# A change to a kernel

A Trainium2 kernel in Tile. Each change is traced through the code before it is run; then its result is given, and at the end why.

## The inputs

From the reference program:

~~~python
D_MODEL = 1024
BATCH = 1
SEQ = 1024
DEPTH = 1
DEC_BATCH = 1
DEC_SEQ = 32
PAST_LEN = 512
CHUNK = 64
N_META = 16
Q_BLOCK = 128
SB_HEADS = 8
SB_HEAD_DIM = 64
SB_WIDTH = SB_HEADS * SB_HEAD_DIM
HG_HEADS = 4
HG_HEAD_DIM = 128
HG_WIDTH = HG_HEADS * HG_HEAD_DIM
D_FF = 2816
EPS = 1e-6
IN_SPLITS = [SB_WIDTH, SB_WIDTH, SB_WIDTH, HG_WIDTH, HG_WIDTH, HG_WIDTH, HG_WIDTH, D_MODEL, D_MODEL]
N_IN = sum(IN_SPLITS)
kernel_name = 'streaming_stickbreak_hgrn2_macaron'
_drawn_inputs = setup_inputs
def setup_inputs(seed: int = 0) -> dict:
    key = jax.random.key(seed)
    ks = jax.random.split(key, 32)
    nrm = lambda k, s, sc: jax.random.normal(k, s, jnp.float32) * sc
    gain = lambda k, s: 1.0 + 0.02 * jax.random.normal(k, s, jnp.float32)
    L_cache = N_META + PAST_LEN
    return {
        'x_prompt': nrm(ks[0], (BATCH, SEQ, D_MODEL), 1.0),
        'x_sample': nrm(ks[1], (DEC_BATCH, DEC_SEQ, D_MODEL), 1.0),
        'cache_sb_k': nrm(ks[2], (DEPTH, DEC_BATCH, L_cache, SB_HEADS, SB_HEAD_DIM), 1.0),
        'cache_sb_v': nrm(ks[3], (DEPTH, DEC_BATCH, L_cache, SB_HEADS, SB_HEAD_DIM), 1.0),
        'state_hgrn': nrm(ks[4], (DEPTH, DEC_BATCH, HG_HEADS, HG_HEAD_DIM, HG_HEAD_DIM), 0.5),
        'meta_tokens': nrm(ks[5], (N_META, D_MODEL), 1.0),
        'ffn1_norm': gain(ks[6], (DEPTH, D_MODEL)),
        'ffn1_w_gate': nrm(ks[7], (DEPTH, D_MODEL, D_FF), D_MODEL ** -0.5),
        'ffn1_w_up': nrm(ks[8], (DEPTH, D_MODEL, D_FF), D_MODEL ** -0.5),
        'ffn1_w_down': nrm(ks[9], (DEPTH, D_FF, D_MODEL), D_FF ** -0.5),
        'mix_norm': gain(ks[10], (DEPTH, D_MODEL)),
        'w_in': nrm(ks[11], (DEPTH, D_MODEL, N_IN), D_MODEL ** -0.5),
        'b_gate': nrm(ks[12], (DEPTH, 2 * D_MODEL), 0.02),
        'hg_lb_logits': nrm(ks[13], (DEPTH + 1, HG_WIDTH), 0.1),
        'hg_out_norm': gain(ks[14], (DEPTH, HG_WIDTH)),
        'w_branch_a': nrm(ks[15], (DEPTH, SB_WIDTH, D_MODEL), SB_WIDTH ** -0.5),
        'w_branch_b': nrm(ks[16], (DEPTH, HG_WIDTH, D_MODEL), HG_WIDTH ** -0.5),
        'w_out': nrm(ks[17], (DEPTH, D_MODEL, D_MODEL), D_MODEL ** -0.5),
        'ffn2_norm': gain(ks[18], (DEPTH, D_MODEL)),
        'ffn2_w_gate': nrm(ks[19], (DEPTH, D_MODEL, D_FF), D_MODEL ** -0.5),
        'ffn2_w_up': nrm(ks[20], (DEPTH, D_MODEL, D_FF), D_MODEL ** -0.5),
        'ffn2_w_down': nrm(ks[21], (DEPTH, D_FF, D_MODEL), D_FF ** -0.5),
        'final_norm': gain(ks[22], (D_MODEL,)),
    }
def setup_inputs(seed=0):
    import zlib
    import numpy as np
    out = dict(_drawn_inputs(seed))
    spreads = {}
    factors = {'ffn1_norm': 5.47,
     'b_gate': 22.554,
     'hg_out_norm': 64.0,
     'ffn2_norm': 8.0,
     'final_norm': 7.965,
     'cache_sb_k': 8.0,
     'cache_sb_v': 6.738}
    for name, (base, spread) in spreads.items():
        noise = np.random.default_rng([zlib.crc32(name.encode()), seed]).standard_normal(out[name].shape)
        drawn = base * np.exp(spread * noise) if base else spread * noise
        out[name] = __import__('jax').numpy.asarray(drawn.astype(out[name].dtype))
    for name, factor in factors.items():
        out[name] = (out[name] * factor).astype(out[name].dtype)
    return out
~~~

## The kernel

This version passes the check below. Parts that the changes do not touch are left out, as marked.

~~~python
from contextlib import ExitStack
import numpy as np
import concourse.bass as bass
import concourse.tile as tile
from concourse import mybir
from concourse._compat import with_exitstack
F32 = mybir.dt.float32
F32R = mybir.dt.float32r
BF16 = mybir.dt.bfloat16
AF = mybir.ActivationFunctionType
ALU = mybir.AluOpType
AX = mybir.AxisListType
P = 128
D = 1024
KC = D // P
N_META = 16
SEQ = 1024
NS = 32
T = N_META + SEQ + NS
SAMP0 = N_META + SEQ
TT = ((0, 400), (400, 384), (784, 288))
TD = ((16, 384), (400, 384), (784, 288))
TW = 400
QW = T // 4
QW2 = (T - N_META) // 4
SLOTS = (3, 3, 2)
PLACES = ((0, 0, 0), (1, 0, 0), (1, 1, 0), (0, 1, 0), (0, 0, 1), (1, 0, 1), (1, 1, 1), (0, 1, 1))
NAMES = ("B11", "T3", "B21", "T2", "T4", "T1", "B22")
D_FF = 2816
FC = D_FF // P
# ... lines 31 to 39 left out
GW = 384
LEVELS = (64, 32, 16, 8, 4, 2, 1)
NF = len(LEVELS) - 1
def _constants():
    ident = np.eye(P, dtype=np.float32)
    ones = np.ones((P, P), np.float32)
# ... lines 46 to 51 left out
        same = (s[:, None] // (2 * L)) == (s[None, :] // (2 * L))
# ... lines 53 to 55 left out
    masks.append(np.eye(BL, dtype=np.float32))
    masks = np.tile(np.stack(masks, 1).reshape(BL, NF * BL), (4, 1))
    return np.ascontiguousarray(
        np.concatenate([ident, ones, causal, sample, masks], 1))
C_ID, C_ON, C_CA, C_SM, C_HG, C_END = 0, 128, 256, 384, 416, 416 + NF * BL
BANKS = {"mm": 2, "z": 4, "tr": 1, "o": 1}
def rev(ap):
    last = ap.ap[-1]
    return bass.AP(ap.tensor, ap.offset + (last[1] - 1) * last[0],
                   [list(x) for x in ap.ap[:-1]] + [[-last[0], last[1]]])
@with_exitstack
def tile_encoder_step(ctx, tc, x_prompt, x_sample, cache_k, cache_v, state_hgrn, meta_tokens,
                      ffn1_norm, ffn1_w_gate, ffn1_w_up, ffn1_w_down, mix_norm, w_in, b_gate,
                      hg_lb_logits, hg_out_norm, w_branch_a, w_branch_b, w_out,
                      ffn2_norm, ffn2_w_gate, ffn2_w_up, ffn2_w_down, final_norm, const,
                      y_prompt, y_sample, o_pk, o_pv, o_phg, o_sk, o_sv, o_shg):
    nc = tc.nc
    V, A, G = nc.vector, nc.scalar, nc.gpsimd
    class InOrder:
        on, last = False, None
        def queue(self, made):
            if self.on:
                if self.last is not None:
                    tc.add_manual_dep(made.ins, self.last.name, order, reason="order")
                self.last = made.ins
            return made
        def matmul(self, *args, **more):
            return self.queue(nc.tensor.matmul(*args, **more))
        def transpose(self, *args, **more):
            return self.queue(nc.tensor.transpose(*args, **more))
    PE = InOrder()
    table = {"set": None, "used": []}
    order = mybir.DependencyInfo(mybir.DependencyClass.NoSync, mybir.DependencyReason.DATA)
    def functions(name):
        load = A.preload_act_table_set(name).ins
# ... lines 91 to 93 left out
    def act(out, in_, func, **more):
        i = A.activation(out, in_, func, **more).ins
        tc.add_manual_dep(i, table["set"].name, order, reason="table")
        table["used"].append(i)
    base = ctx.enter_context(tc.tile_pool(name="base", bufs=1))
    wp = ctx.enter_context(tc.tile_pool(name="wp", bufs=3))
    banks = {}
    def psum(kind):
        if "pool" in banks:
            banks.pop("pool").__exit__(None, None, None)
# ... lines 104 to 106 left out
    dram = ctx.enter_context(tc.tile_pool(name="dram", bufs=1, space=bass.MemoryType.DRAM))
    psum("singles")
    rot = [0]
    def bank(tag=None, rotate=False):
        if rotate:
            tag = ("mm", "z", "mm", "z", "tr", "z", "o", "z")[rot[0] % 8]
            rot[0] += 1
        return banks["of"].tile([P, 512], F32, tag=tag, name=f"ps_{tag}", bufs=BANKS[tag])
    def two_banks(tag):
        return banks["of"].tile([P, 2, 512], F32, tag=tag, name=tag, bufs=2 if tag == "pu" else 1)
# ... lines 117 to 123 left out
    ones = cst[:, C_ON:C_ON + P]
    gains = base.tile([P, 3, KC], F32, name="gains")
    nc.gpsimd.dma_start(gains[:, 0, :], ffn1_norm[0].rearrange("(k p) -> p k", p=P))
# ... lines 127 to 133 left out
    class Wide:
        def __init__(self, tag, dt):
            self.tiles = [base.tile([P, KC, max(n, SLOTS[j] * QW // 2)], dt, tag=f"{tag}{j}", name=f"{tag}{j}")
                          for j, (_, n) in enumerate(TT)]
        def __getitem__(self, key):
            p, k, s = key
            for tile_, (t0, n) in zip(self.tiles, TT):
# ... lines 141 to 144 left out
    def weights(parts, own=None):
        raw = wp.tile([P, D], F32, tag="raw", name="raw", bufs=2)
        n = 0
        for src, k in parts:
            m = src.shape[-1]
            dst = raw[:, n:n + k * m]
            if k > 1:
                nc.sync.dma_start(dst.rearrange("p (k m) -> p k m", k=k),
                                  src.rearrange("(k p) m -> p k m", p=P))
            else:
                nc.sync.dma_start(dst, src)
            n += k * m
        if own is None:
            hi = wp.tile([P, D], F32R, tag="whi", name="whi")
            lo = wp.tile([P, D], F32R, tag="wlo", name="wlo")
        else:
            hi, lo = own()
        A.activation(hi, raw, AF.Copy)
        V.tensor_tensor(lo, raw, hi.bitcast(F32), op=ALU.subtract)
        return hi, lo
    mark = [None]
    def products(ps, n, terms):
        last = len(terms) - 1
        for j, (wh, wl, xh, xl) in enumerate(terms):
            PE.matmul(ps[:, :n], wh, xh, start=(j == 0), stop=False)
            PE.matmul(ps[:, :n], wh, xl, start=False, stop=False)
            mark[0] = PE.matmul(ps[:, :n], wl, xh, start=False, stop=(j == last)).ins
    def ktile(w, k):
        return w[:, k * P:(k + 1) * P]
    def split(dst_h, dst_l, src):
        A.activation(dst_h, src, AF.Copy)
        V.tensor_tensor(dst_l, src, dst_h.bitcast(F32), op=ALU.subtract)
    width = [TW]
    homes = {"junk": ("ms", 1), "diag": ("ys", 1)}
    def temp(pool, tag, bufs=2):
        tag, bufs = homes.get(tag, (tag, bufs))
        return pool.tile([P, width[0]], F32, tag=tag, name=f"t_{tag}", bufs=bufs)
    def normalise(pool, srcs, xh, xl, j, R, t0, n):
        s = slice(t0, t0 + n)
        for k in range(KC):
            g = gains[:, j, k:k + 1]
            A.activation(xh[:, k, s], srcs[k], AF.Copy, scale=g)
            V.scalar_tensor_tensor(xl[:, k, s], srcs[k], g, xh[:, k, s].bitcast(F32),
                                   op0=ALU.mult, op1=ALU.subtract)
        tots = []
        for first, last, eng in ((0, 5, G), (5, KC, V)):
            tot = temp(pool, "ys" if tots else "ms", 1)
            A.activation(tot[:, :n], srcs[first], AF.Square)
            for k in range(first + 1, last):
                sq = temp(pool, "sq")
                A.activation(sq[:, :n], srcs[k], AF.Square)
                eng.tensor_tensor(tot[:, :n], tot[:, :n], sq[:, :n], op=ALU.add)
            tots.append(tot)
        def finish():
            ps = bank(rotate=True)
            PE.matmul(ps[:, :n], ones, tots[0][:, :n], start=True, stop=False)
            PE.matmul(ps[:, :n], ones, tots[1][:, :n], start=False, stop=True)
# ... lines 202 to 210 stand in the diff
        y = pool.tile([P, width[0]], F32, tag="ys", name="ys", bufs=1)[:, :n]
        A.activation(ms, ps[:, :n], AF.Identity, scale=1.0 / D, bias=epsb)
        act(y, ms, AF.Ln)
        act(y, y, AF.Exp, scale=-0.5)
        eng.tensor_tensor(ms, ms, y, op=ALU.mult)
        eng.tensor_tensor(ms, ms, y, op=ALU.mult)
        eng.tensor_scalar(ms, ms, -0.5, 1.5, op0=ALU.mult, op1=ALU.add)
        eng.tensor_tensor(R[:, s], y, ms, op=ALU.mult)
    def chunks(acc, t0, n):
        return [acc[:, k, t0:t0 + n] for k in range(KC)]
    def silu(out, in_):
        if table["name"] != "silu_and_others":
            functions("silu_and_others")
        act(out, in_, AF.Silu)
    x1_dram = dram.tile([P, KC, T], F32, name="x1_dram")
    gate_dram = dram.tile([16, P, T], F32, name="gate_dram")
    x0_dram = dram.tile([P, KC, T], F32, name="x0_dram")
    x2_dram = dram.tile([P, KC, T], F32, name="x2_dram")
    mid_dram = [dram.tile([FC // 2, P, 2, 7, 2, qw], F32, name=f"mid{j}_dram") for j, qw in enumerate((QW, QW2))]
    bg = base.tile([P, 16], F32, name="bg")
    hgn = base.tile([P, HG], F32, name="hgn")
    lg = base.tile([P, 2, HG], F32, name="lg")
    def constants():
        nc.sync.dma_start(cst2, const[:, C_CA:])
        for j, g in ((1, mix_norm), (2, ffn2_norm)):
            nc.sync.dma_start(gains[:, j, :], g[0].rearrange("(k p) -> p k", p=P))
        nc.sync.dma_start(bg, b_gate[0].rearrange("(k p) -> p k", p=P))
# ... lines 238 to 240 left out
    def slots(tag, j, dt, n=None, qw=QW):
        n = SLOTS[j] if n is None else n
        return base.tile([P, n, 4, qw], dt, tag=f"{tag}{j}", name=f"{tag}{j}s")
    def product(ps, w, x, first):
        wh, wl = w
        xh, xl = x
        n = xh.shape[-1]
        for k in range(4):
            for j, (a, b) in enumerate(((wh, xh), (wh, xl), (wl, xh))):
                mark[0] = PE.matmul(ps[:, :n], ktile(a, k), b[:, k, :], start=(first and k == 0 and j == 0),
                                    stop=(k == 3 and j == 2), skip_group_check=True).ins
    class Seven:
        def __init__(self, pool, t0, qw, w_gate, w_up, mids, tags, homes):
            self.pool, self.t0, self.qw, self.w_gate, self.w_up, self.tags = pool, t0, qw, w_gate, w_up, tags
            self.mids, self.homes = mids, homes
            self.B, self.X, self.ahead = {}, {}, {}
            self.gs, self.later, self.groups = [], [], 0
            self.stages = ["R", "st", "s", "s", "R", "st", "s"]
        def tile(self, name, shape, dt=F32):
            tag, bufs = self.tags[name]
            return self.pool.tile(shape, dt, tag=tag, name=name, bufs=bufs)
        def where(self, g, th, b):
            c = self.t0 + (2 * b + th) * self.qw
            return g[:, c:c + self.qw]
        def send(self, i, gs):
            def part(c, th):
                return gs[c][:, self.t0:].rearrange("p (b t n) -> p b t n", b=2, t=2)[:, :, th]
            def away(name, v, left=None, right=None):
                def work():
                    if left is not None:
                        V.tensor_tensor(v, left, right, op=ALU.subtract)
                    at = self.stages.pop(0) if i == FC // 2 - 1 else ("R", "st")[len(self.later) % 2]
                    shape = [P, 2, 2, self.qw]
                    if at == "R":
                        st = base.tile(shape, F32R, tag="R", name="st")
                    elif at == "st":
                        st = self.pool.tile(shape, F32R, tag="st", name="st", bufs=1)
                    else:
                        st = self.tile(at, shape, F32R)
                    split(st[:, :, 0], st[:, :, 1], v)
                    nc.gpsimd.dma_start(self.mids[i, :, :, NAMES.index(name)], st.bitcast(F32))
                self.later.append(work)
            b11, b12, b21, b22 = (part(c, th) for c in range(2) for th in range(2))
            away("B11", b11)
            away("T1", b11, b12, b11)
            away("B21", b21)
            away("T3", b12, b22, b12)
            away("B22", b22)
            away("T2", b22, b22, b11)
            away("T4", b21, b21, b22)
        def tick(self):
            self.groups += 1
            if self.later and self.groups % 2:
# ... lines 294 to 303 stand in the diff
                b, th = divmod(q, 2)
                pss = []
                for wh, wl in (gw, uw):
                    ps = bank(rotate=True)
                    for kh in range(2):
# ... lines 309 to 314 stand in the diff
            self.gs.append(g)
            if len(self.gs) == 2:
                self.send(0, self.gs)
        def spare(self):
            return [self.tile("raw2", [P, D], F32R) for _ in range(2)]
        def hilo(self, raw, n):
            h = wp.tile([P, D], F32R, tag="whi", name="whi")
            l = wp.tile([P, D], F32R, tag="wlo", name="wlo")
            split(h[:, :n], l[:, :n], raw)
            return [(h[:, x:x + 512], l[:, x:x + 512]) for x in range(0, n, 512)]
        def unit(self, w, i, gs, gate):
            qw, where, hilo, X = self.qw, self.where, self.hilo, self.X
            raws = []
            for x in range(2):
                raw = self.tile("raw2", [P, D]) if x else wp.tile([P, D], F32, tag="raw", name="raw", bufs=2)
                c = 2 * i + x
                nc.sync.dma_start(raw.rearrange("p (k m) -> p k m", k=KC),
                                  w[0][:, c * P:(c + 1) * P].rearrange("(k p) m -> p k m", p=P))
                raws.append(raw)
            a11, a12, a21, a22 = (r[:, x:x + 512] for r in raws for x in (0, 512))
            A11, A12 = hilo(raws[0], D)
            sa = self.tile("S", [P, D])
            s2, s1 = sa[:, :512], sa[:, 512:]
            V.tensor_tensor(s1, a21, a22, op=ALU.add)
# ... lines 339 to 345 left out
            def out(c, th, b, part, ps):
                to = where(gs[c], th, b)
                if gate:
                    if part is not None:
                        V.tensor_tensor(to, part, ps[:, :qw], op=ALU.add)
                    silu(to, ps[:, :qw] if part is None else to)
                else:
                    if part is not None:
                        V.tensor_tensor(part, part, ps[:, :qw], op=ALU.add)
                    V.tensor_tensor(to, ps[:, :qw] if part is None else part, to, op=ALU.mult)
            parts = [self.tile("s", [P, 4, qw]) for b in range(2)]
            x, y, z = {}, {}, {}
            def first(b):
                x[b] = bank(rotate=True)
                product(x[b], A11, X["B11", b], True)
                A.activation(parts[b][:, 0], x[b][:, :qw], AF.Copy)
            def second(b):
                z[b] = bank(rotate=True)
# ... lines 364 to 368 left out
            def fourth(b):
                y[b] = bank(rotate=True)
# ... lines 371 to 381 left out
            steps = first, second, third, fourth, fifth, sixth, seventh
# ... lines 383 to 391 left out
        def rest(self):
            for i in range(1, FC // 2):
                gs = [self.tile("g", [P, T]) for _ in range(2)]
                self.unit(self.w_gate, i, gs, True)
                self.unit(self.w_up, i, gs, False)
                while self.later:
                    self.later.pop(0)()
                self.send(i, gs)
        class Home:
            def __init__(self, ff, i):
                self.ff, self.i, self.at = ff, i, {}
            def load(self, b):
                ff, j = self.ff, self.i % 3
                tag, n = ((("xh0", 6), ("xh1", 6)), (("xl0", 6), ("xl1", 6)), (("xh2", 4), ("xl2", 4)))[j][b]
                t = base.tile([P, n, 2, ff.qw], F32R, tag=tag, name=f"u_{tag}")
                nc.sync.dma_start(t.bitcast(F32), ff.mids[self.i, :, b, 0:n])
                for x in range(n):
                    self.at[NAMES[x], b] = t[:, x]
            def load_rest(self):
                ff, j = self.ff, self.i % 3
                x = 6 if j < 2 else 4
                for tag, bufs in ff.homes[j]:
                    t = ff.pool.tile([P, 2, 2, ff.qw], F32R, tag=tag, name=f"u_{tag}", bufs=bufs)
                    nc.sync.dma_start(t.bitcast(F32), ff.mids[self.i, :, :, x])
# ... lines 416 to 424 left out
        def lanes(self, w, which, own=None):
            raw = wp.tile([P, D], F32, tag="raw", name="raw", bufs=2)
# ... lines 427 to 432 left out
            else:
                for l, (k, m) in enumerate(which):
# ... lines 435 to 438 left out
            ah, al = [self.tile(own[0] if own else "g", [P, 3, 2, P], F32R) for _ in range(2)]
            split(ah[:, 0], al[:, 0], a11)
            split(ah[:, 1], al[:, 1], a12)
            split(ah[:, 2], al[:, 2], a22)
            s = self.tile("S", [P, 4, 2, P])
            V.tensor_tensor(s[:, 2], a21, a22, op=ALU.add)
# ... lines 445 to 447 left out
            if own and own[1]:
                sh, sl = [self.tile(own[1], [P, 4, 2, P], F32R) for _ in range(2)]
            else:
                sh = wp.tile([P, 4, 2, P], F32R, tag="whi", name="whi")
                sl = wp.tile([P, 4, 2, P], F32R, tag="wlo", name="wlo")
            split(sh, sl, s)
            out = {name: (ah[:, x], al[:, x]) for x, name in enumerate(("A11", "A12", "A22"))}
            out.update({name: (sh[:, x], sl[:, x]) for x, name in enumerate(("S3", "S2", "S1", "S4"))})
            return out
        def down(self, w, resid, final, after, early):
            qw, last = self.qw, FC // 2 - 1
            accs = [slots("acc", j, F32, None, qw) for j in range(3)]
            self.acc = acc = [accs[m // 3][:, m % 3] for m in range(KC)]
            begun = set()
            class Job:
                def __init__(job, units, mp, b=None):
                    job.units, job.mp, job.b, job.done = units, mp, b, None
                def tile(job, tag):
                    return two_banks(tag) if job.b is None else bank("o" if tag == "pf" else "z")
                def at(job, ps):
                    return ps[:, :, :qw] if job.b is None else ps[:, :qw]
                def product(job, ps, a, x, first):
                    for b in range(2) if job.b is None else (job.b,):
                        to = ps[:, b, :qw] if job.b is None else ps[:, :qw]
                        for u, (unit, W, lane) in enumerate(job.units):
                            (wh, wl), v = W[a], unit.at[x, b]
                            for j, (p, q) in enumerate(((wh, 0), (wh, 1), (wl, 0))):
                                mark[0] = PE.matmul(to, p[:, lane], v[:, q], start=(first and u == 0 and j == 0),
                                                    stop=(u == len(job.units) - 1 and j == 2),
                                                    skip_group_check=True).ins
# ... lines 478 to 512 left out
            def run(jobs):
# ... lines 514 to 519 left out
                before = None
                for job in jobs:
# ... lines 522 to 534 left out
                    before = job
# ... lines 536 to 557 left out
            ahead = self.lanes(w, ((0, 0), (1, 0)), ("raw2", None))
# ... lines 559 to 592 left out
    with tc.tile_pool(name="f1", bufs=2) as pool:
        ff = Seven(pool, 0, QW, ffn1_w_gate, ffn1_w_up, mid_dram[0],
                   dict(g=("g", 4), s=("s", 2), S=("S", 2), raw2=("raw2", 2)),
                   ((("xe2", 1),), (("xe3", 1),), (("xe0", 1), ("xe1", 1), ("st", 1))))
        B, X = ff.B, ff.X
        def f32s(tag, bufs=2):
# ... lines 599 to 622 left out
        R = base.tile([P, T], F32, tag="R", name="R")
        functions("silu_and_others")
        def scales(tiles):
# ... lines 626 to 628 left out
            for j, xt in enumerate(tiles):
                for h in range(2):
                    junk = temp(pool, "junk")
                    A.activation(junk.bitcast(BF16)[:, :512], xt[:, h * 512:(h + 1) * 512], AF.Square,
                                 accum_out=ss[:, h, j:j + 1])
            ms, y, r1 = ss[:, 0, :m], ss[:, 1, :m], ss[:, 2, :m]
# ... lines 635 to 653 left out
        hi, lo = ([slots(tag, j, F32R) for j in range(3)] for tag in ("xh", "xl"))
        def kept(x):
            return hi[x // 3][:, x % 3], lo[x // 3][:, x % 3]
        B.update({key: kept(x) for x, key in enumerate(PLACES)})
        plain = [slots("acc", j, F32, 3) for j in range(2)]
        last = [extra(j, F32) for j in range(2)]
        def value(kh, th, b):
            return last[b] if (kh, th) == (1, 0) else plain[b][:, {(0, 0): 0, (0, 1): 1, (1, 1): 2}[kh, th]]
        def columns(q):
            b, th = divmod(q, 2)
# ... lines 664 to 678 left out
        def sums(b):
# ... lines 680 to 682 left out
            if b == 0:
                free = slots("acc", 2, F32R)
# ... lines 685 to 692 left out
            free = slots("acc", b, F32R)
# ... lines 694 to 723 left out
        homes.update(sq=("S", 2))
        def early1():
            fed["w"] = weights([(w_in[0][:, COL_ZF:COL_ZF + P], KC)])
        def after1(b):
            if "R" not in fed:
                fed.update(xh=big("xh", F32R), xl=big("xl", F32R), R=base.tile([P, T], F32, tag="R", name="R"))
# ... lines 730 to 736 left out
        waiting.pop(0)()
# ... lines 738 to 740 left out
        xh, xl, R = xh1, xl1, R1
        def project(col, evac, tiles=TT):
            project_all([(col, evac)], tiles)
        def project_all(units, tiles=TT, rotate=False, between=None, ahead=()):
            ws = list(ahead) + [weights([(w_in[0][:, col:col + P], KC)]) for col, _ in units[len(ahead):]]
# ... lines 746 to 761 left out
        def zf_unit(h):
            def evac(ps, t0, n):
# ... lines 764 to 766 left out
                if not waiting:
# ... lines 768 to 773 left out
        PE.on = True
        project_all([zf_unit(h) for h in range(3)], TT, True, lambda: waiting and waiting.pop(0)(),
                    [fed["w"]])
        PE.on, PE.last = False, None
# ... lines 778 to 789 left out
    with tc.tile_pool(name="hg", bufs=1) as pool:
# ... lines 791 to 848 left out
        def decays(f, kg, q, r0, wr, wf):
# ... lines 850 to 859 left out
            ms = [m]
# ... lines 861 to 898 left out
            last = None
# ... lines 900 to 903 left out
            if wr > wf:
# ... lines 905 to 910 left out
                last = by_block[32][:, wf // 32:wf // 32 + 1]
# ... lines 912 to 915 left out
        for h in range(HG):
            qs, ivs, ims = heads.pop(h)
            S = None
            for g, (t0, n) in enumerate(TT):
# ... lines 920 to 931 left out
                ms, qe, kd, total = decays(f, kg, q, r0, wr, wf)
# ... lines 933 to 1013 left out
                sq = pool.tile([P, GW], F32, tag="gst", name="sq", bufs=2)
# ... lines 1015 to 1034 left out
    with tc.tile_pool(name="at", bufs=1) as pool:
# ... lines 1036 to 1042 left out
        def fine(p):
            out = []
            for name in "qk":
                out.append([pool.tile([P, SEQ], F32R, tag=name + x, name=name + x) for x in "hl"])
# ... lines 1047 to 1051 left out
        def weigh(parts, n, carry):
# ... lines 1053 to 1063 left out
            one = oneb[:rows, 0:1].to_broadcast([rows, n])
# ... lines 1065 to 1068 left out
        def flip(at, rows, cols, tag="tr"):
# ... lines 1070 to 1082 left out
        class Whole:
            def __init__(self, p, i, k0, k1, carry, group):
                self.p, self.i, self.k0, self.k1, self.carry, self.group = p, i, k0, k1, carry, group
                self.n = k1 - k0
                self.diag = k1 == P * (i + 1)
                self.cols = [(c, P) for c in range(0, self.n, P)]
# ... lines 1089 to 1124 left out
        class Ends:
            rows = slice(0, 2 * NS)
            def __init__(self, p, k0, k1, carry, group):
                self.p, self.k0, self.k1, self.carry, self.group = p, k0, k1, carry, group
                self.n = k1 - k0
                self.cols = [(c, min(P, self.n)) for c in range(0, self.n, P)]
# ... lines 1131 to 1158 left out
        class Cached:
            n = 256
            def __init__(self, p, both):
                self.p, self.both = p, both
            def scores(self):
                p = self.p
                kc = pool.tile([P, 5, P], F32, tag="raw", name="kc", bufs=3)
# ... lines 1166 to 1188 left out
            def flips(self):
# ... lines 1190 to 1206 left out
                if p % 2 == 1:
                    a1, carry = weigh([(slice(0, P), zs[:, 512:560])], 48, None)
                    a0, _ = weigh([(slice(0, P), zs[:, 0:512])], 512, carry)
# ... lines 1210 to 1213 left out
        class Sample:
            n = 256
            def __init__(self, p, both):
                self.p, self.both = p, both
            def scores(self):
                pass
            def flips(self):
                a1, a0 = self.both["at"]
                self.T = (flip(a1, P, [(0, N_META), (N_META, NS)]),
                          flip(a0, P, [(c, P) for c in range(0, 512, P)], "z"))
            def values(self):
                po = bank("o")
                T1, T0 = self.T
                for x in range(2):
                    pp_, vc_, vs_ = self.p + x, self.both["vc"][x], self.both["vs"][x]
                    oc = x * NS
                    for e in range(2):
                        rs = slice(e * HD, (e + 1) * HD)
# ... lines 1232 to 1234 left out
                        PE.matmul(out, vc_[:N_META, 4, rs], T1[:N_META, r0:r0 + 32], start=False, stop=False)
# ... lines 1236 to 1239 left out
        def projected(p, name):
            f = pool.tile([P, T], F32, tag="raw", name="raw", bufs=3)
# ... lines 1242 to 1245 left out
            def done():
                kept = samp.setdefault(p, {})
                if name != "v":
                    raws.setdefault(p, {})[name], kept[name] = f, keep(f, p, name)
# ... lines 1250 to 1253 left out
                kept["v"] = vs
                return rows_out(p, f, o_pv, o_sv, vt, vs)
            return col + p * P, evac, TT, done
        def gate(j):
            return gate_spec(pool, j) + (TD, lambda: [])
        def rows_out(p, src, dp, ds, vt, vs):
            hs = slice(2 * p, 2 * p + 2)
            kt = [None]
            def block(g):
                ps = bank("mm")
                for j in range(4):
                    c = g * 512 + j * P
                    PE.transpose(ps[:, j * P:(j + 1) * P], src[:, c:c + P], ident)
                if vt is not None:
                    dst = vt[:, 4 * g:4 * g + 4, :]
                else:
                    dst = pool.tile([P, 4, P], F32, tag="kt", name="kt", bufs=1)
                A.activation(dst, ps.rearrange("p (j c) -> p j c", c=P), AF.Copy)
                r0 = g * 512
                for e in range(2):
                    nc.sync.dma_start(
                        dp[0, 0, r0:r0 + 512, 2 * p + e, :].rearrange("(j r) c -> r j c", r=P),
                        dst[:, :, e * HD:(e + 1) * HD])
            def ends_():
                ps = bank("mm")
                PE.transpose(ps[:N_META, :P], src[:, SEQ:SAMP0], ident)
                PE.transpose(ps[:NS, P:2 * P], src[:, SAMP0:SAMP0 + NS], ident)
                if vt is not None:
                    dm, dsm = vt[:N_META, 8, :], vs
                else:
                    dm = pool.tile([N_META, P], F32, tag="gst", name="km", bufs=2)
                    dsm = pool.tile([NS, P], F32, tag="gst", name="ks", bufs=2)
                V.tensor_copy(dm, ps[:N_META, :P])
# ... lines 1287 to 1289 left out
            return [lambda: block(0), lambda: block(1), ends_]
        def stream(makers):
            specs = {}
            def ready(j):
                if j < len(makers) and j not in specs:
                    spec = makers[j]()
                    specs[j] = spec, weights([(w_in[0][:, spec[0]:spec[0] + P], KC)])
            ready(0)
            for j in range(len(makers)):
                (_, evac, tiles, done), (wh, wl) = specs.pop(j)
                for x, (t0, n) in enumerate(tiles):
                    ps = bank("mm")
                    products(ps, n, [(ktile(wh, k), ktile(wl, k), xh[:, k, t0:t0 + n], xl[:, k, t0:t0 + n])
                                     for k in range(KC)])
# ... lines 1304 to 1306 left out
                    yield done() if x == len(tiles) - 1 else []
        def pair_units(p):
            return [lambda name=name: projected(p, name) for name in "vkq"]
        def run_chunk(source, late):
            for work in next(source):
                late.append(work)
        pieces = []
        for p in range(4):
            carry, group = [None], {}
            pieces += [Ends(p, k0, k1, carry, group) for k0, k1 in ((SEQ, SAMP0), (512, SEQ), (0, 512))]
            for i in range(8):
# ... lines 1318 to 1320 left out
                pieces += [Whole(p, i, k0, k1, carry, group) for k0, k1 in ([(0, n)] if i < 4 else [(512, n), (0, 512)])]
        both = [{"vc": [], "vs": []} for _ in range(2)]
        pieces += [Cached(p, both[p // 2]) for p in range(4)] + [Sample(2 * x, both[x]) for x in range(2)]
        late = []
        first = stream(pair_units(0))
        for _ in range(9):
            run_chunk(first, late)
        todo = [12, 12, 12, 3 * (len(units) - 4), 3]
        gates = [lambda j=j: gate(j) for j in units]
        fill = stream([u for p in range(1, 4) for u in pair_units(p) + [gates.pop(0)]] + gates)
        PE.on = True
        while late:
            late.pop(0)()
        stages = [[x for x in pieces if getattr(x, "p", 0) == p and isinstance(x, (Whole, Ends))] for p in range(4)]
        stages.append(pieces[-6:])
        share = {}
        for count, stage in zip(todo, stages):
# ... lines 1338 to 1343 left out
        AHEAD = 2
        for x in pieces[:AHEAD]:
            x.scores()
        for s in range(len(pieces) + 1):
            if s:
                pieces[s - 1].values()
            if s < len(pieces):
                pieces[s].flips()
                if s + AHEAD < len(pieces):
                    pieces[s + AHEAD].scores()
                if late:
                    late.pop(0)()
                for _ in range(share[id(pieces[s])]):
                    run_chunk(fill, late)
        PE.on = False
    oh, ol = big("xh", F32R), big("xl", F32R)
    for t0, n in TD:
        for k in range(KC):
            split(oh[:, k, t0:t0 + n], ol[:, k, t0:t0 + n], oab[:, k, t0:t0 + n])
    width[0] = GW
    with tc.tile_pool(name="f2", bufs=2) as pool:
# ... lines 1365 to 1432 stand in the diff
            def less(out, kh, th, other, oh=None):
                cuts = sorted({x for q in (2 * b, 2 * b + 1) for c, _, w in pieces(q) for x in (c, c + w)})
                def at(kh, th, c, w):
                    t = N_META + (2 * b + th) * QW2 + c
                    return acc[:, 4 * kh:4 * kh + 4, t:t + w]
                for c, e in zip(cuts, cuts[1:]):
                    o = other[:, :, c:e] if oh is None else at(other, oh, c, e - c)
                    V.tensor_tensor(out[:, :, c:e], at(kh, th, c, e - c), o, op=ALU.subtract)
            def extra():
                return pool.tile([P, 4, QW2], F32R, tag="mh", name="xe", bufs=4)
            t1, t2 = f32s("S"), f32s("S")
            less(t1, 0, 1, 0, 0)
            if b == 0:
                X["T1", b] = extra(), extra()
                split(*X["T1", b], t1)
            less(t2, 1, 1, t1)
            if b == 0:
                X["T2", b] = extra(), extra()
                split(*X["T2", b], t2)
            t4 = f32s("s")
            less(t4, 1, 0, t2)
            if b == 0:
                t3 = f32s("S")
                less(t3, 1, 1, 0, 1)
                free = slots("acc", 0, F32R, None, QW2)
                X["T3", b] = free[:, 0], free[:, 1]
                X["spare"] = free[:, 2]
            else:
                t3 = ff.tile("g", [P, 4, QW2])
                less(t3, 1, 1, 0, 1)
                free = slots("acc", 1, F32R, None, QW2)
                X["T1", b] = X["spare"], free[:, 0]
                X["T2", b] = free[:, 1], free[:, 2]
                free = slots("acc", 2, F32R, None, QW2)
                X["T3", b] = free[:, 0], free[:, 1]
                split(*X["T1", b], t1)
# ... lines 1469 to 1508 stand in the diff
        for b in range(2):
            X["T4", b] = B[0, 1, b]
            split(*X["T4", b], t4s[b])
            X["B11", b], X["B21", b], X["B22", b] = B[0, 0, b], B[1, 0, b], B[1, 1, b]
        ff.rest()
        found = []
        def after2(half):
            if not found:
                found.append(base.tile([P, D], F32, tag="R", name="gfin"))
                nc.sync.dma_start(found[0], final_norm[None, :].to_broadcast([P, D]))
            gfin, = found
            acc = [a.rearrange("p q n -> p (q n)") for a in ff.acc]
            def rows(j):
                c0, r = (j * P, P) if j < 8 else (SEQ, NS)
                yt = pool.tile([P, D], F32, tag="gb", name="yt")
                ss = pool.tile([P, 2], F32, tag="ss", name="ss")
                junk = temp(pool, "junk").bitcast(BF16)[:, :512]
                pss = []
                for hf in range(2):
                    ps = bank(rotate=True) if half else bank(("mm", "mm", "tr")[rot[0] % 3])
                    rot[0] += not half
                    for k in range(4):
                        PE.transpose(ps[:r, k * P:(k + 1) * P], acc[4 * hf + k][:, c0:c0 + r], ident)
                    A.activation(junk[:r], ps[:r], AF.Square, accum_out=ss[:r, hf:hf + 1])
                    pss.append(ps)
                rs = pool.tile([P, 1], F32, tag="rs", name="rs")
                V.tensor_tensor(rs[:r], ss[:r, 0:1], ss[:r, 1:2], op=ALU.add)
                act(rs[:r], rs[:r], AF.Sqrt, scale=1.0 / D, bias=epsb[:r])
                V.reciprocal(rs[:r], rs[:r])
                for hf in range(2):
                    cs = slice(hf * 512, (hf + 1) * 512)
                    V.scalar_tensor_tensor(yt[:r, cs], pss[hf][:r], rs[:r], gfin[:r, cs],
# ... lines 1541 to 1546 left out
        ff.down(ffn2_w_down, x2_dram, "sqrt_and_others", after2, None)
    psum(None)
_INS = ["x_prompt", "x_sample", "cache_sb_k", "cache_sb_v", "state_hgrn", "meta_tokens",
        "ffn1_norm", "ffn1_w_gate", "ffn1_w_up", "ffn1_w_down", "mix_norm", "w_in", "b_gate",
        "hg_lb_logits", "hg_out_norm", "w_branch_a", "w_branch_b", "w_out",
        "ffn2_norm", "ffn2_w_gate", "ffn2_w_up", "ffn2_w_down", "final_norm"]
_OUTS = [(1, SEQ, D), (1, NS, D), (1, 1, N_META + SEQ, SB_HEADS, HD), (1, 1, N_META + SEQ, SB_HEADS, HD),
         (1, 1, HG, P, P), (1, 1, NS, SB_HEADS, HD), (1, 1, NS, SB_HEADS, HD), (1, 1, HG, P, P)]
def kernel(**inputs):
# ... lines 1556 to 1559 left out
    for name in _INS + ["const"]:
        a = _constants() if name == "const" else np.ascontiguousarray(inputs[name])
        arrays[f"in_{name}_dram"] = a
        args.append(nc.dram_tensor(f"in_{name}_dram", a.shape, mybir.dt.from_np(a.dtype), kind="ExternalInput").ap())
    for i, shape in enumerate(_OUTS):
        args.append(nc.dram_tensor(f"out_{i}_dram", shape, F32, kind="ExternalOutput").ap())
# ... lines 1566 to 1569 left out
~~~

## The check

Each version is built for the chip and then run in the instruction-level simulator with its race detector on. The run must end, and the outputs must be finite and agree with the reference within bounds. A version can fail by a data race, a semaphore race, a deadlock, NaN or inf, wrong values, a read of memory that it has not written, or a refusal by the build. The simulator fills memory that was never written with NaN and refuses most reads of bytes that still belong to an earlier tile. Tile gives a tile its slot at its first write; tiles of one tag take their slots in the order in which the code first writes them, while other ready work may be reordered; a deadlock over slots is found when the kernel is built.

## Change 1, to the kernel above

~~~diff
--- before.py
+++ after.py
@@ -202,9 +202,6 @@
             scale_rows(pool, ps, R, t0, n)
         waiting.append(finish)
     waiting = []
-    def finish_one():
-        while waiting:
-            waiting.pop(0)()
     def scale_rows(pool, ps, R, t0, n, eng=G):
         s = slice(t0, t0 + n)
         ms = pool.tile([P, width[0]], F32, tag="ms", name="ms", bufs=1)[:, :n]
@@ -294,10 +291,9 @@
                 self.later.pop(0)()
         def block(self, w, c):
             return weights([(w[0][:, c * P:(c + 1) * P], KC)])
-        def plain(self, c, before=lambda q: None, after=lambda q: None):
+        def plain(self, c, before=lambda q: None, after=lambda q: None, amid=lambda q: None):
             qw, where = self.qw, self.where
-            gw = self.ahead.pop(c) if c in self.ahead else self.block(self.w_gate, c)
-            uw = self.block(self.w_up, c)
+            gw, uw = self.ahead.pop(c, None) or [self.block(w, c) for w in (self.w_gate, self.w_up)]
             g = self.tile("g", [P, T])
             for q in range(4):
                 before(q)
@@ -309,6 +305,8 @@
                         ks = slice(kh * 512, (kh + 1) * 512)
                         product(ps, (wh[:, ks], wl[:, ks]), self.B[kh, th, b], kh == 0)
                     pss.append(ps)
+                    if len(pss) == 1:
+                        amid(q)
                 after(q)
                 silu(where(g, th, b), pss[0][:, :qw])
                 V.tensor_tensor(where(g, th, b), pss[1][:, :qw], where(g, th, b), op=ALU.mult)
@@ -1365,68 +1363,66 @@
         acc = big("acc", F32)
         for t0, n in TD:
             nc.sync.dma_start(acc[:, :, t0:t0 + n], x1_dram[:, :, t0:t0 + n])
-        def merge(m):
-            wh, wl = weights([(w_branch_a[0][:, m * P:(m + 1) * P], 4), (w_branch_b[0][:, m * P:(m + 1) * P], 4)])
-            mh = pool.tile([P, T], F32R, tag="mh", name="mh", bufs=4)
-            ml = pool.tile([P, T], F32R, tag="ml", name="ml", bufs=4)
-            ga = pool.tile([P, T], F32, tag="ga", name="ga")
-            gb = pool.tile([P, T], F32, tag="gb", name="gb")
-            for j, g in ((m, ga), (8 + m, gb)):
-                nc.sync.dma_start(g[:, N_META:], gate_dram[j, :, N_META:])
-                act(g[:, N_META:], g[:, N_META:], AF.Sigmoid, bias=bg[:, j:j + 1])
-            for t0, n in TD:
+        class Merge:
+            def __init__(self, m):
+                self.w = weights([(w_branch_a[0][:, m * P:(m + 1) * P], 4),
+                                  (w_branch_b[0][:, m * P:(m + 1) * P], 4)])
+                self.mh = pool.tile([P, T], F32R, tag="mh", name="mh", bufs=4)
+                self.ml = pool.tile([P, T], F32R, tag="ml", name="ml", bufs=4)
+                self.g = [pool.tile([P, T], F32, tag=tag, name=tag) for tag in ("ga", "gb")]
+                for j, g in zip((m, 8 + m), self.g):
+                    nc.sync.dma_start(g[:, N_META:], gate_dram[j, :, N_META:])
+                    act(g[:, N_META:], g[:, N_META:], AF.Sigmoid, bias=bg[:, j:j + 1])
+            def tile(self, t0, n):
                 s = slice(t0, t0 + n)
-                for k0, g in ((0, ga), (4, gb)):
+                wh, wl = self.w
+                for k0, g in zip((0, 4), self.g):
                     ps = bank(rotate=True)
                     products(ps, n, [(ktile(wh, k), ktile(wl, k), oh[:, k, s], ol[:, k, s])
                                      for k in range(k0, k0 + 4)])
                     V.tensor_tensor(g[:, s], ps[:, :n], g[:, s], op=ALU.mult)
+                ga, gb = self.g
                 G.tensor_tensor(ga[:, s], ga[:, s], gb[:, s], op=ALU.add)
-                split(mh[:, s], ml[:, s], ga[:, s])
-            return mh, ml
+                split(self.mh[:, s], self.ml[:, s], ga[:, s])
         R2 = base.tile([P, T], F32, tag="R", name="R")
         ff = Seven(pool, N_META, QW2, ffn2_w_gate, ffn2_w_up, mid_dram[1],
                    dict(g=("ml", 4), s=("ga", 2), S=("gb", 2), raw2=("raw2", 2)),
                    ((("mh", 4),), (("mh", 4),), (("mh", 4), ("mh", 4), ("st", 1))))
         B, X = ff.B, ff.X
-        homes.update(tot=("ga", 2), sq=("gb", 2), junk=("ms", 1))
-        def squares(t0, n):
-            tots = []
-            for first, last, eng in ((0, 4, G), (4, KC, V)):
-                tot = temp(pool, "tot")
-                A.activation(tot[:, :n], acc[:, first, t0:t0 + n], AF.Square)
+        homes.update(junk=("ms", 1))
+        def squares(t0, n, free):
+            s = slice(t0, t0 + n)
+            tots = [f[:, s] for f in free[:2]]
+            sqs = [f[:, s] for f in free[2:]]
+            for first, last, eng, tot in ((0, 4, G, tots[0]), (4, KC, V, tots[1])):
+                A.activation(tot, acc[:, first, s], AF.Square)
                 for k in range(first + 1, last):
-                    sq = temp(pool, "sq")
-                    A.activation(sq[:, :n], acc[:, k, t0:t0 + n], AF.Square)
-                    eng.tensor_tensor(tot[:, :n], tot[:, :n], sq[:, :n], op=ALU.add)
-                tots.append(tot)
+                    sq = sqs[k % 2]
+                    A.activation(sq, acc[:, k, s], AF.Square)
+                    eng.tensor_tensor(tot, tot, sq, op=ALU.add)
             def finish():
                 ps = bank(rotate=True)
-                PE.matmul(ps[:, :n], ones, tots[0][:, :n], start=True, stop=False)
-                PE.matmul(ps[:, :n], ones, tots[1][:, :n], start=False, stop=True)
+                PE.matmul(ps[:, :n], ones, tots[0], start=True, stop=False)
+                PE.matmul(ps[:, :n], ones, tots[1], start=False, stop=True)
                 scale_rows(pool, ps, R2, t0, n, V)
-                operands(t0, n)
-            waiting.append(finish)
-        def kept():
-            hi, lo = ([slots(tag, j, F32R, None, QW2) for j in range(3)] for tag in ("xh", "xl"))
-            B.update({key: (hi[x // 3][:, x % 3], lo[x // 3][:, x % 3]) for x, key in enumerate(PLACES)})
+            return finish
+        def kept(j):
+            hi, lo = (slots(tag, j, F32R, None, QW2) for tag in ("xh", "xl"))
+            B.update({key: (hi[:, x % 3], lo[:, x % 3]) for x, key in enumerate(PLACES) if x // 3 == j})
         def pieces(q):
             a, e = N_META + q * QW2, N_META + (q + 1) * QW2
             return [(max(a, t0) - a, max(a, t0), min(e, t0 + n) - max(a, t0)) for t0, n in TD
                     if max(a, t0) < min(e, t0 + n)]
         def operands(t0, n):
-            for q in range(4):
-                for c, t, w in pieces(q):
-                    if not t0 <= t < t0 + n:
-                        continue
-                    b, th = divmod(q, 2)
-                    for kh in range(2):
-                        for k in range(4 * kh, 4 * kh + 4):
-                            v = acc[:, k, t:t + w]
-                            V.scalar_tensor_tensor(v, v, gains[:, 2, k:k + 1], R2[:, t:t + w],
-                                                   op0=ALU.mult, op1=ALU.mult)
-                        h, l = B[kh, th, b]
-                        split(h[:, :, c:c + w], l[:, :, c:c + w], acc[:, 4 * kh:4 * kh + 4, t:t + w])
+            def part(q, kh, c, t, w):
+                for k in range(4 * kh, 4 * kh + 4):
+                    v = acc[:, k, t:t + w]
+                    V.scalar_tensor_tensor(v, v, gains[:, 2, k:k + 1], R2[:, t:t + w],
+                                           op0=ALU.mult, op1=ALU.mult)
+                h, l = B[kh, q % 2, q // 2]
+                split(h[:, :, c:c + w], l[:, :, c:c + w], acc[:, 4 * kh:4 * kh + 4, t:t + w])
+            return [lambda x=(q, kh) + p: part(*x) for q in range(4) for p in pieces(q) if t0 <= p[1] < t0 + n
+                    for kh in range(2)]
         def sums(b):
             def f32s(tag):
                 return ff.tile(tag, [P, 4, QW2])
@@ -1469,40 +1465,63 @@
                 split(*X["T2", b], t2)
             split(*X["T3", b], t3)
             return t4
-        def out_block(cs, mids, last):
-            ws = [weights([(w_out[0][c * P:(c + 1) * P, :], 1)], ff.spare if x == 2 else None) for x, c in enumerate(cs)]
-            def one(m, t0, n):
-                s = slice(t0, t0 + n)
-                ps = bank(rotate=True)
-                products(ps, n, [(ktile(wh, m), ktile(wl, m), mh[:, s], ml[:, s])
-                                 for (wh, wl), (mh, ml) in zip(ws, mids)])
-                V.tensor_tensor(acc[:, m, s], ps[:, :n], acc[:, m, s], op=ALU.add)
-            if last:
-                ff.ahead[0] = ff.block(ffn2_w_gate, 0)
+        def one(ws, mids, ms, s):
+            pss = [bank(rotate=True) for _ in ms]
+            for x, ((wh, wl), u) in enumerate(zip(ws, mids)):
+                for m, ps in zip(ms, pss):
+                    for j, (w, v) in enumerate(((wh, u.mh), (wh, u.ml), (wl, u.mh))):
+                        mark[0] = PE.matmul(ps[:, :s.stop - s.start], ktile(w, m), v[:, s], start=(x == 0 and j == 0),
+                                            stop=(x == len(ws) - 1 and j == 2), skip_group_check=True).ins
+            for m, ps in zip(ms, pss):
+                V.tensor_tensor(acc[:, m, s], ps[:, :s.stop - s.start], acc[:, m, s], op=ALU.add)
+                yield m
+        def out_weights(c, own=None):
+            return weights([(w_out[0][c * P:(c + 1) * P, :], 1)], own)
+        def out_block(cs, mids):
+            ws = [out_weights(c) for c in cs]
+            for m in range(KC):
                 for t0, n in TD:
-                    for m in range(KC):
-                        one(m, t0, n)
-                        if m % 2:
-                            nc.sync.dma_start(x2_dram[:, m - 1:m + 1, t0:t0 + n], acc[:, m - 1:m + 1, t0:t0 + n])
-                        if m == 2:
-                            finish_one()
-                    squares(t0, n)
-            else:
-                for m in range(KC):
-                    for t0, n in TD:
-                        one(m, t0, n)
+                    list(one(ws, mids, (m,), slice(t0, t0 + n)))
         mids = {}
-        for m in range(KC):
-            mids[m] = merge(m)
+        for m in range(6):
+            mids[m] = Merge(m)
+            for t in TD:
+                mids[m].tile(*t)
             if m in (2, 4):
-                out_block((m - 2, m - 1), [mids.pop(m - 2), mids.pop(m - 1)], False)
-            if m == 6:
-                out_block((4,), [mids.pop(4)], False)
+                out_block((m - 2, m - 1), [mids.pop(m - 2), mids.pop(m - 1)])
+        u6, u7 = Merge(6), Merge(7)
         functions("natural_log_exp_and_others")
-        kept()
+        u6.tile(*TD[0])
+        out_block((4, 5), [mids.pop(4), mids.pop(5)])
         PE.on = True
-        out_block((5, 6, 7), [mids.pop(m) for m in range(5, KC)], True)
-        ff.plain(0, after=lambda q: finish_one())
+        ws = [out_weights(6), out_weights(7, ff.spare)]
+        finish, todo = None, []
+        for j, (t0, n) in enumerate(TD):
+            if j:
+                u6.tile(t0, n)
+                finish()
+            u7.tile(t0, n)
+            kept(j)
+            if j:
+                todo += operands(*TD[j - 1])
+            if j == 2:
+                ff.ahead[0] = [ff.block(w, 0) for w in (ffn2_w_gate, ffn2_w_up)]
+            for ms in (range(4), range(4, KC)):
+                for m in one(ws, (u6, u7), ms, slice(t0, t0 + n)):
+                    if m % 2:
+                        nc.sync.dma_start(x2_dram[:, m - 1:m + 1, t0:t0 + n], acc[:, m - 1:m + 1, t0:t0 + n])
+                        if todo:
+                            todo.pop(0)()
+            finish = squares(t0, n, u6.g + u7.g)
+        def amid(q):
+            if q == 0:
+                finish()
+                todo.extend(operands(*TD[2]))
+        def after(q):
+            for _ in range(2):
+                if todo:
+                    todo.pop(0)()
+        ff.plain(0, amid=amid, after=after)
         PE.on, PE.last = False, None
         t4s = [sums(b) for b in range(2)]
         ff.plain(1)
~~~

### Trace

**1. Hunks in order.**
- `finish_one` is removed.
- `plain` gains `amid`, and `ff.ahead` now holds a pair (gate and up weights).
- `merge` becomes class `Merge`, which holds `w`, `mh`, `ml`, `g` (tags whi, wlo, mh, ml, ga, gb). `tile` does one column range.
- `squares` uses the ga/gb tiles as scratch. `kept(j)` takes xh/xl one part at a time. `operands` returns a list of closures.
- `one` works over several columns with interleaved matmuls; `out_weights` is new and `out_block` is rewritten.
- The driver now makes `u6` and `u7` together, runs `out_block((4, 5))`, then a loop over `TD`.

**2. `kept(j)` against `oh`, `ol`.** Is an xh part taken while still being read? `oh` is split by `TT` into xh0 (columns 0–399), xh1 (400–783) and xh2 (784–1071). `u6.tile(*TD[0])`, before the loop, and `u7.tile` at j=0 read xh0 before `kept(0)`. At j=1 both units read xh1 before `kept(1)`, and j=2 is alike. Merges 0 to 5 finished earlier. Slot size: 3·4·264 = 3168 elements against 8·402 = 3216, so it fits.

**3. Are the `B` keys present before use?** QW2 = 264, so quarters start at 16, 280, 544, 808. `operands(TD[0])` touches q0 (width 264) and q1 (120), which are `PLACES` 0, 1, 3, 2. Place 3 needs part 1, and `kept(1)` runs before those closures at j=1. `operands(TD[1])` touches q1 and q2, places 3, 2, 4, 5, all in parts 0 and 1. `operands(TD[2])` uses places 4 to 7, after `kept(2)`. Each key exists in time.

**4. Does `R2` precede the closures?** At j=1 `finish()` runs `scale_rows` for `TD[0]`, and `todo += operands(*TD[0])` follows. The last `finish()` runs in `amid(0)`, before the extend. Counts: `TD[0]` gives 2 pieces × 2 halves = 4 closures, popped at the four odd m of j=1. `TD[1]` gives 4, popped at j=2. `TD[2]` gives q2 width 24 and q3, 4 closures, popped two each at q=0 and q=1 of `plain(0)`. Quarter 2 is multiplied at q=2, after all of them. The ranges written in place in `acc` had already been sent to `x2_dram` and squared in program order.

**5. `squares` scratch.** `free` is u6.ga, u6.gb, u7.ga, u7.gb, restricted to slice `s`. By then `u6.tile` and `u7.tile` for that `s` have read their gates, and the gates of later ranges lie in other columns. The `sqs[k % 2]` reuse is ordinary tracked reuse. GpSimd touches only SBUF here, which it can access.

**6. PSUM in `one`.** Up to four banks are taken by rotation, one group each, with `start` on the first matmul of each. In the Trainium skill's terms `first_mm` clears bits over one bank and its quadrants; since each group has its own bank, interleaving does not clear another's bits. Four consecutive rotation entries need at most mm 2, z 2, or z with tr and o, within `BANKS`. The adds on VectorE take only one PSUM input each. This holds.

**7. mh, ml, ga and gb slots.** At `u6, u7 = Merge(6), Merge(7)` the live mh tiles are those of units 4, 5, 6, 7: four, with `bufs=4`. ga and gb: two live, pool `bufs=2`. Exactly full, with no excess.

**8. whi and wlo slots.** `wp` is opened with `bufs=3`, and `hi = wp.tile([P, D], F32R, tag="whi", name="whi")` sets no other count. Are there ever four whole live tiles? Through m=5, a unit's weights are finished after its three `tile` calls. At m=2, `out_block((0, 1))` needs two more, and unit 2's pair has no reads left: two live.

For the tail, allocations in code order are:
- `Merge(6)` calls `weights` in its constructor: whi number 1.
- `Merge(7)` likewise: number 2.
- `u6.tile(*TD[0])` reads number 1, but `u6.tile` reads it again at j=1 and j=2. Number 2 is read first at j=0 by `u7.tile`.
- `out_block((4, 5))` runs `ws = [out_weights(c) for c in cs]`, with `own=None`: `out_weights(4)` takes number 3 and `out_weights(5)` wants number 4.

Four live tiles meet three slots. The same holds for wlo.

**9. Can a slot come free for number 4?** Number 1 frees only after `u6.tile(*TD[2])` at j=2, and number 2 after `u7.tile(*TD[2])`. Those depend on later work: at j=1, `finish()` needs the squares of `acc` range 0, and these follow the adds of `out_block((4, 5))` to the same `acc` columns. Furthermore `out_weights(6)` takes its whi after number 4 in tag order.

Could number 3 be released early by reordering? Its matmuls occur for 8 m × 3 ranges = 24 groups. Each group is x=0 with weights 4, then x=1 with weights 5, then the add that frees the bank. PSUM has 8 banks in all (2 + 4 + 1 + 1), so at most 8 groups can perform their weights-4 half. The others need a bank, whose release needs weights 5. Number 3 therefore cannot be finished without number 4.

Can u6 and u7 run ahead out of order? Their tiles at ranges 1 and 2 need rotating banks too, whose first writes follow the 24 groups in each tag's order. So number 1 and number 2 cannot be released first either. The cycle is closed: weights 5 wait for a slot, and every holder waits on weights 5.

**10. Remaining allocations.** `ws = [out_weights(6), out_weights(7, ff.spare)]` puts the seventh in raw2, giving numbers u6, u7, w6: three live, fitting. At j=2 the two `ff.block` tiles come after the last `u6.tile` and `u7.tile`, with w6: again three. The tail loop is thus counted to the limit of three, while `out_block((4, 5))`, run inside u6's and u7's lifetime, is one over. `raw` has two slots and is consumed at once by the copy and the subtract.

**11. Weighing.** Steps 2 to 7 leave no fault in the new accesses. Step 8's count is certain from the printed lines and does not depend on the schedule. Forecast: the build finds the slot deadlock on whi/wlo at `out_weights(5)`, before any simulation.

Verdict before the run: it deadlocks (chance of passing: 4 in 100).

### Result

The version deadlocked.

~~~text
DeadlockException: Deadlock detected!
Tile whi_19003 (needed by I-19005, InstActivation from kernel.py::162) is waiting for a slot of tag 'whi' (without tag= or offset=, a tile's tag is its name) of pool 'wp' (bufs=3); all of that tag's slots are held by whi_18936, whi_18951, whi_18997.
Tile raw_19205 (needed by I-19206, InstDMACopy from kernel.py::155) is waiting for a slot of tag 'raw' (without tag= or offset=, a tile's tag is its name) of pool 'wp' (bufs=2); all of that tag's slots are held by raw_19001, raw_19199.
Tile ps_z_19071 (needed by I-19072, InstMatmult from kernel.py::83) is waiting for a slot of tag 'z' of pool 'singles' (bufs=4); all of that tag's slots are held by ps_z_19007, ps_z_19023, ps_z_19039, ps_z_19055.
Tile ps_o_19079 (needed by I-19080, InstMatmult from kernel.py::83) is waiting for a slot of tag 'o' of pool 'singles' (bufs=1); all of that tag's slots are held by ps_o_19015.
Tile ps_mm_19095 (needed by I-19096, InstMatmult from kernel.py::83) is waiting for a slot of tag 'mm' of pool 'singles' (bufs=2); all of that tag's slots are held by ps_mm_19031, ps_mm_19047.
Tile ps_tr_19127 (needed by I-19128, InstMatmult from kernel.py::83) is waiting for a slot of tag 'tr' of pool 'singles' (bufs=1); all of that tag's slots are held by ps_tr_19063.
If the tiles on a line above must be live at the same time, raise bufs= for their tag or give some of them another tag.
  line 1585, in kernel: with tile.TileContext(nc) as tc:
~~~

## Trying a fix

Steps 8 and 9 found it: `whi_18936`, `whi_18951` and `whi_18997` belong to units 6, 7 and `out_weights(4)`; `whi_19003` is `out_weights(5)`. The raw and bank lines follow from it. The repair supplies a fourth pair from `raw2`, idle until `out_weights(7, ff.spare)`, keeping the new order.

~~~diff
--- before.py
+++ after.py
@@ -1478,6 +1478,6 @@
         def out_weights(c, own=None):
             return weights([(w_out[0][c * P:(c + 1) * P, :], 1)], own)
-        def out_block(cs, mids):
-            ws = [out_weights(c) for c in cs]
+        def out_block(cs, mids, own=None):
+            ws = [out_weights(c, own if x else None) for x, c in enumerate(cs)]
             for m in range(KC):
                 for t0, n in TD:
@@ -1493,5 +1493,5 @@
         functions("natural_log_exp_and_others")
         u6.tile(*TD[0])
-        out_block((4, 5), [mids.pop(4), mids.pop(5)])
+        out_block((4, 5), [mids.pop(4), mids.pop(5)], ff.spare)
         PE.on = True
         ws = [out_weights(6), out_weights(7, ff.spare)]
~~~

Units 6 and 7 and weights 4 now fill the three `whi` and `wlo` slots, and weights 5 fill both `raw2` slots. Weights 6 and 7 follow once weights 4 and 5 are read, which needs nothing later. No tag or buffer is added, so the space total stays. At j=2 the count is again three. The remaining risk is a second fault in the rewritten tail, which the build never reached; steps 2 to 7 and a recount of the slots show none. Chance of passing: 88 in 100.

The patched version passed the check.

The run confirms that the slot wait is gone, and the check found no second fault in the tail; it ran in the simulator, not on a chip. The patch cures the fault and keeps the new order. Its price is one more wait: weights 7 now wait for `raw2` until weights 5 are read. Calling `out_block` for block 4 and then for block 5 would also hold the count at three, with one more addition into `acc` per group; that is untested.

## Why change 1 failed

The rule that decides the case is that a pair of weights holds its whi and wlo slots until its last read, and that `wp` gives each tag three. It comes from the code and the message. Before the change, `merge` used its weights wholly inside one call, so no pair outlived it and `out_block` found at least two slots that could come free. The constructor of `Merge` stretched that life across `out_block((4, 5), ...)`.

On a chip. The build stops while the instructions are being ordered, so no program exists and nothing reaches a chip.

The trace in hindsight. Step 8 decided it, and step 9 closed the cycle with the count of 8 banks against 24 groups, which the message bears out with eight held banks.

One step is false. Step 10 says raw "is consumed at once by the copy and the subtract". In the stuck build the copy into weights 5's whi tile cannot run, so their raw tile stays held, the next raw tile takes the second slot and a third waits.

Step 8's "The same holds for wlo" has the same count, but the message names no wlo tile. The first result left steps 2 to 7 untested; the patched version keeps the `kept`, `operands`, `squares` and `one` lines that they cleared, and it passed. Step 10's counts of three in the tail also hold there.

To carry over. When a change constructs weight-holding objects earlier and keeps them over later calls, count the tag's live tiles at every allocation made between construction and last read, against `bufs`, and check whether a full set of PSUM banks stops the holders from retiring.
